# A change to a kernel

A Trainium2 kernel in Tile. Each change is traced through the code before it is run; then its result is given, and at the end why.

## The inputs

From the reference program:

~~~python
D_MODEL = 1024
BATCH = 1
SEQ = 2048
DEPTH = 1
MEM_LEN = 256
HEAD_DIM = 64
CHUNK = 128
A_GROUPS = 4
A_WIDTH = D_MODEL // 2
A_GROUP_W = A_WIDTH // A_GROUPS
SWA_HEADS = 4
SWA_KV_HEADS = 2
SWA_WIDTH = SWA_HEADS * HEAD_DIM
SWA_KV_WIDTH = SWA_KV_HEADS * HEAD_DIM
WINDOW = 128
MEM_HEADS = 4
MEM_WIDTH = MEM_HEADS * HEAD_DIM
MIX_WIDTH = A_WIDTH + SWA_WIDTH + MEM_WIDTH
IN_WIDTH = 2 * A_WIDTH + SWA_WIDTH + 2 * SWA_KV_WIDTH + MEM_WIDTH + MIX_WIDTH
N_BUCKETS = 32
MAX_DISTANCE = 128
EPS = 1e-6
NEG = -1e30
kernel_name = "hymba_gmlp_swa_sink_memxattn_layer"
_drawn_inputs = setup_inputs
def setup_inputs(seed: int = 0) -> dict:
    key = jax.random.key(seed)
    ks = jax.random.split(key, 16)
    f32 = jnp.float32
    x = jax.random.normal(ks[0], (BATCH, SEQ, D_MODEL), f32)
    mem = jax.random.normal(ks[1], (BATCH, MEM_LEN, D_MODEL), f32)
    pre_norm_g = 1.0 + 0.05 * jax.random.normal(ks[2], (DEPTH, D_MODEL), f32)
    post_norm_g = 1.0 + 0.05 * jax.random.normal(ks[3], (DEPTH, D_MODEL), f32)
    mem_norm_g = 1.0 + 0.05 * jax.random.normal(ks[4], (DEPTH, D_MODEL), f32)
    w_in = jax.random.normal(ks[5], (DEPTH, D_MODEL, IN_WIDTH), f32) * D_MODEL ** -0.5
    w_mem_kv = jax.random.normal(ks[6], (DEPTH, D_MODEL, 2 * MEM_WIDTH), f32) * D_MODEL ** -0.5
    v_norm_g = 1.0 + 0.05 * jax.random.normal(ks[7], (DEPTH, A_WIDTH), f32)
    v_norm_b = 0.02 * jax.random.normal(ks[8], (DEPTH, A_WIDTH), f32)
    w_spatial = jax.random.normal(ks[9], (DEPTH, A_GROUPS, CHUNK, CHUNK), f32) * CHUNK ** -0.5
    b_spatial = 1.0 + 0.1 * jax.random.normal(ks[10], (DEPTH, A_GROUPS, CHUNK), f32)
    attn_sinks = 0.5 * jax.random.normal(ks[11], (DEPTH, SWA_HEADS), f32)
    rel_bias = 0.5 * jax.random.normal(ks[12], (N_BUCKETS, SWA_HEADS), f32)
    w_out = jax.random.normal(ks[13], (DEPTH, MIX_WIDTH, D_MODEL), f32) * MIX_WIDTH ** -0.5
    return {"x": x, "mem": mem, "pre_norm_g": pre_norm_g, "post_norm_g": post_norm_g,
            "mem_norm_g": mem_norm_g, "w_in": w_in, "w_mem_kv": w_mem_kv,
            "v_norm_g": v_norm_g, "v_norm_b": v_norm_b, "w_spatial": w_spatial,
            "b_spatial": b_spatial, "attn_sinks": attn_sinks, "rel_bias": rel_bias,
            "w_out": w_out}
def setup_inputs(seed=0):
    import zlib
    import numpy as np
    out = dict(_drawn_inputs(seed))
    spreads = {}
    factors = {'mem_norm_g': 8.0,
     'v_norm_g': 16.544,
     'v_norm_b': 42.891,
     'attn_sinks': 64.0,
     'b_spatial': 5.411,
     'rel_bias': 8.0}
    for name, (base, spread) in spreads.items():
        noise = np.random.default_rng([zlib.crc32(name.encode()), seed]).standard_normal(out[name].shape)
        drawn = base * np.exp(spread * noise) if base else spread * noise
        out[name] = __import__('jax').numpy.asarray(drawn.astype(out[name].dtype))
    for name, factor in factors.items():
        out[name] = (out[name] * factor).astype(out[name].dtype)
    return out
~~~

## The kernel

This version passes the check below. Parts that the changes do not touch are left out, as marked.

~~~python
import math
from contextlib import ExitStack
import concourse.bass as bass
import concourse.tile as tile
from concourse import mybir
from concourse.masks import make_identity
from concourse._compat import with_exitstack
F32 = mybir.dt.float32
F32R = mybir.dt.float32r
AF = mybir.ActivationFunctionType
ALU = mybir.AluOpType
AX = mybir.AxisListType
P = 128
D = 1024
KC = D // P
SEQ = 2048
TS = 512
NT = SEQ // TS
MEM = 256
EPS = 1e-6
NEG = -1e30
SCRATCH = 1024
SCALE = 64 ** -0.5
U_V, U_SV, U_K, U_Q, U_MQ, U_Z, U_U, U_O, U_MK, U_MV = 0, 4, 5, 6, 8, 10, 18, 22, 30, 32
N_UNITS = 34
W_OPS = ("B11", "B21", "B22", "T1", "T2", "T3", "T4")
STORE_AFTER = 6
LATE = ((U_Z + 6, 0), (U_Z + 7, 0), (U_V, 1), (U_V + 1, 1), (U_V + 2, 1))
TURN_SLOT = 30
PRE = 28
N_SLOTS = (36, 84, 28, 84)
BASE = tuple(sum(N_SLOTS[:t]) + PRE * (t + 1) for t in range(NT))
NEXT_STATS = (-8, 18, -23)
LOADS = (((24, (0,), "xk"), (25, (1,), "xk"), (30, (2, 3), "S0"), (30, (4, 5), "S1"), (35, (6,), "e"), (36, (7,), "e")),
         ((60, (0, 1, 2, 3), "pT"), (61, (4,), "oh"), (61, (5,), "bcs"), (62, (6,), "xk"), (63, (7,), "xk")),
         ((4, (0,), "xk"), (9, (1,), "xk"), (17, (2,), "xk"), (19, (3,), "xk"),
          (22, (4,), "xk"), (25, (5,), "xk"), (28, (6,), "xk"), (31, (7,), "xk")))
MAKES = ((32, 33, 35, 36, 38, 39, 41, 42), (66, 68, 70, 72, 76, 79, 85, 88), (20, 22, 24, 26, 29, 31, 33, 35))
A_SLOTS = ((14, 5, 8, 13, 38, 8, 11),) + ((7, 5, 8, 13, 28, 7, 10),) * 3
H_AT = ((0, 1), (2, 3), (2, 3), (0, 1))
SPARE = 4
LAST_SEQ = (("T1", 0), ("B21", 0), ("T1", 1), ("B22", 0), ("B21", 1), ("T1", 2),
            ("B22", 1), ("B21", 2), ("T1", 3), ("B22", 2), ("B21", 3), ("B22", 3))
FIRST_OPS = ("B11", "T2", "T3", "T4")
SEQ_A = tuple((op, g) for op in FIRST_OPS for g in range(4)) + LAST_SEQ
MIX_SLOTS = ((55, 60), (57, 62), (59, 64), (63, 68), (65, 70), (69, 74), (71, 76), (75, 80))
W_ORDER = ("B11", "T1", "B22", "T3", "T2", "B21", "T4")
WO_SLOTS = ((5, 8, 11, 14, 17, 20, 29), (36, 42, 47, 53, 58, 64, 69))
T_SLOTS = ((0, 2), (0, 21), (1, -6), (1, 8))
H_START = -14
@with_exitstack
def kernel_body(
    ctx: ExitStack,
    tc: tile.TileContext,
    x: bass.AP,
    xT: bass.AP,
    mem: bass.AP,
    memT: bass.AP,
    wst: bass.AP,
    cols: bass.AP,
    gpost: bass.AP,
    wspT: bass.AP,
    bsp: bass.AP,
    sinks: bass.AP,
    rel: bass.AP,
    hot: bass.AP,
    out: bass.AP,
):
    nc = tc.nc
    PSUM = bass.MemoryType.PSUM
    hp = ctx.enter_context(tc.tile_pool(name="hp", bufs=1))
    wp = ctx.enter_context(tc.tile_pool(name="wp", bufs=4))
    phase = ctx.enter_context(ExitStack())
    cp = phase.enter_context(tc.tile_pool(name="cp", bufs=1))
    sp = phase.enter_context(tc.tile_pool(name="sp", bufs=2))
    tiny = phase.enter_context(tc.tile_pool(name="tiny", bufs=2))
    ps_mm = ctx.enter_context(tc.tile_pool(name="ps_mm", bufs=4, space=PSUM))
    ps_t = ctx.enter_context(tc.tile_pool(name="ps_t", bufs=4, space=PSUM))
    dram = ctx.enter_context(tc.tile_pool(name="dram", bufs=1, space=bass.MemoryType.DRAM))
    ctx.enter_context(tc.manual_schedule(engines={mybir.EngineType.PE, mybir.EngineType.SP}))
    def f32(ap):
        return ap.bitcast(F32)
    aside = []
    def split(hi, lo, src, lo_engine=None, urgent=False):
        a = nc.scalar.copy(hi, src)
        b = (lo_engine or nc.vector).tensor_tensor(lo, src, f32(hi), ALU.subtract)
        if urgent:
            given["scalar"], given["vector"] = a, b
    given = {}
    def behind_given():
        edges = ExitStack()
        for ins in given.values():
            edges.enter_context(tc.issue_after(ins.ins))
        return edges
# ... lines 95 to 105 left out
    hs = [hp.tile([P, 2, 4, TS], F32R, name=f"hs{i}") for i in range(4)]
    spare = {}
    def new_spare(half, raw=False):
        name = f"s4{'ab'[half]}"
        spare[half] = hp.tile([P, 2, D], F32 if raw else F32R, tag=name, name=name)
        return spare[half]
    def pair_of(w):
        return w.rearrange("p s n -> p (s n)").rearrange("p (i s n) -> p i s n", i=2, s=2)
    def at_slot(i, s, k):
        return hs[i][:, s, k] if i < 4 else spare[k // 2][:, s, k % 2 * TS : k % 2 * TS + TS]
    def h(t, s, k):
        return at_slot(H_AT[t][k // 4], s, k % 4)
    def quarter(i, n):
        return hs[i][:, :, 2 * n : 2 * n + 2, :].rearrange("p s k n -> p s (k n)")
    ring = [wp.tile([P, 2, D], F32R, name=f"ring{i}", bufs=1) for i in range(3)]
    spare_ring = new_spare(0)
    free = ring + [spare_ring]
    in_use = {}
    split_d = dram.tile([U_O, P, 2, D], F32, name="split_d")
    stored_at = {u: 1 if u < U_SV else 0 for u in range(U_O)}
    tu_d, tz_d = (dram.tile([4, P, D], F32, name=f"t{n}_d") for n in "uz")
    hsum_d = [{n: dram.tile([4, P, TS], F32, name=f"hd_{n}_{p}") for n in ("S1", "S3", "S4")} for p in range(2)]
    hraw_d = [dram.tile([KC, P, TS], F32, name=f"hraw_{t}") if t in (1, 2) else None for t in range(NT)]
    vhat_d = dram.tile([NT, 4, P, TS], F32, name="vhat_d")
    wo_d = {op: dram.tile([2, P, 2, D], F32, name=f"wo_{op}") for op in W_OPS}
    yd = dram.tile([NT, KC, P, TS], F32, name="yd")
    ys2_d = dram.tile([4, P, TS], F32, name="ys2_d")
    made, stores = set(), []
    def raw_tile(name, shape=(P, D)):
        return wp.tile(list(shape), F32, tag="wraw", name=name, bufs=3)
    def piece_of(op, g, n=1):
        src, c = {"B11": (wst[U_U : U_U + 4], 0), "B21": (wst[U_U : U_U + 4], 1), "B22": (wst[U_Z : U_Z + 4], 1),
                  "T1": (tu_d, 0), "T4": (tu_d, 1), "T3": (tz_d, 0), "T2": (tz_d, 1)}[op]
        return src[g : g + n][:, :, c * 512 : c * 512 + 512].rearrange("u p n -> p u n")
    def load_unit(i):
        u, t = order[i][:2]
        if u == "A":
            raws[i] = raw_tile(f"wraw_a{t}", (P, 2, TS))
            (op, g), (op2, g2) = SEQ_A[2 * t : 2 * t + 2]
            if op == op2:
# ... lines 146 to 150 left out
        if u in wo_d or t > stored_at.get(u, 0):
            return
        raws[i] = raw_tile(f"wraw_{t}_{u}")
        for c in (slice(0, 512), slice(512, D)) if i == 0 else (slice(0, D),):
            nc.sync.dma_start(raws[i][:, c], wst[u][:, c])
            yield
    def split_unit(i):
# ... lines 158 to 160 left out
        if i not in raws:
            nc.sync.dma_start(f32(w), wo_d[u][t] if u in wo_d else split_d[u])
            return
        raw = raws.pop(i)
        if u == "A":
            w = pair_of(w)
            with behind_given():
                split(w[:, :, 0], w[:, :, 1], raw, nc.vector)
            return
        for c in (slice(0, 512), slice(512, D)) if i == 0 else (slice(0, D),):
            if i == 0:
                split(w[:, 0, c], w[:, 1, c], raw[:, c])
                continue
            with behind_given() if (u, t) in LATE else ExitStack():
                split(w[:, 0, c], w[:, 1, c], raw[:, c], nc.vector)
        if stored_at.get(u) == t:
            stores.append((i, u, w))
# ... lines 178 to 199 left out
    def rms_rstd(ss, n, eps, name, tag=""):
        c = ss.shape[-1]
        a = tiny.tile([P, c], F32, tag=f"rs_a{c}", name=f"rsa_{name}")
        nc.vector.tensor_scalar(a, ss, 1.0 / n, eps, ALU.mult, ALU.add)
        r = tiny.tile([P, c], F32, tag=f"rs_r{c}{tag}", name=f"rsr_{name}")
        nc.gpsimd.tensor_tensor(r, a, mhalf[:, :c], ALU.pow)
        return r
    ident = cp.tile([P, P], F32, name="ident")
    make_identity(nc, ident)
    turn = sp.tile([P, P], F32, tag="L", name="turn", bufs=4)
    nc.gpsimd.memset(turn, 0.0)
    nc.gpsimd.affine_select(turn, turn, [[1, P]], ALU.not_equal, 1.0, base=1 - P, channel_multiplier=1)
    mhalf = tiny.tile([P, 4], F32, tag="mhalf", name="mhalf", bufs=1)
    nc.vector.memset(mhalf, -0.5)
    colt = tiny.tile([P, 24], F32, tag="colt", name="colt", bufs=1)
    nc.scalar.dma_start(colt, cols)
    rel_t = tiny.tile([33, 4], F32, tag="rel_t", name="rel_t", bufs=1)
    hot_t = sp.tile([33, 383], F32, tag="xk", name="hot_t", bufs=2)
    nc.scalar.dma_start(rel_t, rel)
    nc.scalar.dma_start(hot_t, hot)
    warm = ps_t.tile([P, P], F32, tag="t", name="warm")
    for _ in range(8):
        nc.tensor.matmul(warm, ident, ident, start=True, stop=True)
    g_pre, g_mem = colt[:, 0:8], colt[:, 8:16]
    def first_stats():
        ss = tiny.tile([P, 4], F32, tag="ss", name="ss_0")
        for i in range(4):
            if i % 2 == 0:
                xp = sp.tile([P, 2, D], F32, tag="pT", name=f"xp_{i}", bufs=1)
            xs = xp[:, i % 2, :]
            nc.sync.dma_start(xs, x[i * P : (i + 1) * P, :])
            nc.scalar.activation(xs, xs, AF.Square, accum_out=ss[:, i : i + 1])
            if i < 3:
                yield
        yield rms_rstd(ss, D, EPS, "x0", "x")
    rstd_d = dram.tile([NT, TS], F32, name="rstd_d")
    def next_stats(t):
        r = {}
        parts = tiny.tile([P, 2, 4], F32, tag="ss2", name=f"ss2_{t}")
        def load(n):
            i, c = divmod(n, 2)
            r[n] = sp.tile([P, TS], F32, tag="xk", name=f"xs_{t}_{n}", bufs=2)
            rows = x[t * TS : (t + 1) * TS].rearrange("(p i) d -> p i d", i=4)
            nc.sync.dma_start(r[n], rows[:, i, c * 512 : c * 512 + 512])
        def square(n):
            i, c = divmod(n, 2)
            with behind_given():
                nc.scalar.activation(r[n], r[n], AF.Square, accum_out=parts[:, c, i : i + 1])
        def rstd():
            ss = tiny.tile([P, 4], F32, tag="ss", name=f"ss_{t}")
            nc.vector.tensor_tensor(ss, parts[:, 0], parts[:, 1], ALU.add)
            r["rstd"] = rms_rstd(ss, D, EPS, f"x{t}", "x")
        def to_dram():
            nc.sync.dma_start(rstd_d[t].rearrange("(p i) -> p i", i=4), r["rstd"])
        def from_dram():
            late["bcs", t] = sp.tile([P, TS], F32, tag="bcs", name=f"bcs_{t}", bufs=2)
            nc.sync.dma_start(late["bcs", t], rstd_d[t : t + 1].broadcast_to([P, TS]))
# ... lines 257 to 262 left out
    def along(rstd, t):
        bc = ps_t.tile([P, TS], F32, tag="t", name=f"bc_{t}")
        for i in range(4):
            nc.tensor.matmul(bc[:, i * P : (i + 1) * P], rstd[:, i : i + 1].broadcast_to([P, P]),
                             ident, start=True, stop=True)
        bcs = sp.tile([P, TS], F32, tag="bcs", name=f"bcs_{t}", bufs=2)
        nc.vector.tensor_copy(bcs, bc)
        return bcs
    def first_h(xk, k):
        g = g_pre[:, k : k + 1]
        hi = h(0, 0, k)
        if k == 0:
            nc.scalar.mul(hi[:, 0:256], xk[:, 0:256], g)
            nc.vector.tensor_scalar(hi[:, 256:TS], xk[:, 256:TS], g, None, ALU.mult)
        else:
            nc.scalar.mul(hi, xk, g)
        nc.vector.scalar_tensor_tensor(h(0, 1, k), xk, g, f32(hi), ALU.mult, ALU.subtract)
    raw_x = {}
    def load_x(t, ks, tag):
        if len(ks) == 1:
            raw_x[t, ks[0]] = sp.tile([P, TS], F32, tag=tag, name=f"xk_{t}_{ks[0]}", bufs={"oh": 1, "e": 3}.get(tag, 2))
            nc.sync.dma_start(raw_x[t, ks[0]], xT[t, ks[0]])
            return
        a = sp.tile([P, len(ks), TS], F32, tag=tag, name=f"xj_{t}_{ks[0]}", bufs=1)
        step = ks[1] - ks[0]
        nc.sync.dma_start(a, xT[t, ks[0] : ks[-1] + 1 : step].rearrange("k p n -> p k n"))
        for i, k in enumerate(ks):
            raw_x[t, k] = a[:, i]
    def make_h(t, k):
        xk = raw_x.pop((t, k))
        with behind_given():
            nc.vector.scalar_tensor_tensor(xk, xk, g_pre[:, k : k + 1], late["bcs", t],
                                           ALU.mult, ALU.mult)
            split(h(t, 0, k), h(t, 1, k), xk)
            if t < 3:
                nc.scalar.dma_start(hraw_d[t][k], xk)
    late = {}
    def group(w, t, tag, pool=None, scaled=True, end=None):
        ps = (pool or ps_mm).tile([P, TS], F32, tag="t" if pool else "mm", name=f"g_{tag}")
        n = 0
        for k in range(KC):
            for wi, hi in ((0, 0), (0, 1), (1, 0)):
                nc.tensor.matmul(ps, w[:, wi, k * P : (k + 1) * P], h(t, hi, k),
                                 start=(n == 0), stop=(n == 3 * KC - 1))
                n += 1
            if k % 2 and k < KC - 1:
                slot()
        if end:
            end()
        if t == 0 and scaled:
            sc = sp.tile([P, TS], F32, tag="a", name=f"sc_{tag}", bufs=3)
            nc.vector.tensor_tensor(sc, ps, late["bcs"], ALU.mult)
            ps = sc
        return ps
    wsp = cp.tile([P, 4, P], F32, name="wsp")
    bsp_t = sp.tile([P, 512], F32, tag="xk", name="bsp_t", bufs=2)
    sink_bc = tiny.tile([P, 4], F32, tag="sink_bc", name="sink_bc", bufs=1)
    ones = sp.tile([P, P], F32, tag="L", name="ones", bufs=4)
    addend = cp.tile([P, 4, P], F32, name="addend")
    g_v = tiny.tile([P, 4], F32, tag="g_v", name="g_v", bufs=1)
    bias = cp.tile([P, 4, 256], F32, name="bias")
    vec_d = dram.tile([4, 383], F32, name="vec_d")
    def load_constants():
        nc.sync.dma_start(wsp, wspT)
        nc.sync.dma_start(bsp_t, bsp.broadcast_to([P, 512]))
        nc.sync.dma_start(sink_bc, sinks.broadcast_to([P, 4]))
        nc.vector.memset(ones, 1.0)
        nc.vector.tensor_scalar(g_v, colt[:, 16:20], 0.5, None, ALU.mult)
        nc.gpsimd.affine_select(wsp, wsp, [[0, 4], [1, P]], ALU.is_ge, 0.0, base=0, channel_multiplier=-1)
    def bias_constants():
        ad = ps_t.tile([P, 4, P], F32, tag="t", name="ad")
        nc.tensor.matmul(ad, ones, wsp, start=True, stop=True)
        for g in range(4):
            nc.vector.scalar_tensor_tensor(addend[:, g, :], ad[:, g, :], colt[:, 20 + g : 21 + g],
                                           bsp_t[:, g * P : (g + 1) * P], ALU.mult, ALU.add)
        nc.vector.tensor_scalar(addend, addend, 0.5, None, ALU.mult)
    def bias_vector():
        bv = ps_t.tile([4, 383], F32, tag="t", name="bv")
        nc.tensor.matmul(bv, rel_t, hot_t, start=True, stop=True)
        bvs = sp.tile([4, 383], F32, tag="e", name="bvs", bufs=3)
        nc.scalar.copy(bvs, bv)
        nc.scalar.dma_start(vec_d, bvs)
    def bias_rows():
        src = bass.AP(tensor=vec_d.tensor, offset=vec_d.offset, ap=[[1, P], [383, 4], [1, 256]])
        late["rows"] = sp.tile([P, 4, 256], F32, tag="O", name="bias_rows", bufs=1)
        nc.sync.dma_start(late["rows"], src)
    def bias_turned():
        for i in range(2):
            hs = slice(2 * i, 2 * i + 2)
            bt = ps_t.tile([P, 2, 256], F32, tag="t", name=f"bt_{i}")
            nc.tensor.matmul(bt, turn, late["rows"][:, hs, :], start=True, stop=True)
            nc.scalar.copy(bias[:, hs, :], bt)
    MK = cp.tile([P, 4, 2, MEM], F32R, name="MK")
    MV = cp.tile([P, 2, 4, 2, 64], F32R, name="MV")
    def prep_memory():
        mts = []
        for i in range(2):
            mts.append(sp.tile([P, 4, MEM], F32, tag=f"S{2 + i}", name=f"mt_{i}", bufs=1))
            nc.sync.dma_start(mts[i], memT[:, 4 * i : 4 * i + 4, :])
        ssm = tiny.tile([P, 2], F32, tag="ssm", name="ssm", bufs=1)
        for i in range(2):
            ms = raw_tile(f"ms_{i}")
            nc.sync.dma_start(ms, mem[i * P : (i + 1) * P, :])
            nc.scalar.activation(ms, ms, AF.Square, accum_out=ssm[:, i : i + 1])
# ... lines 367 to 375 left out
    def memory_along():
        bc = ps_t.tile([P, MEM], F32, tag="t", name="bc_mem")
        for i in range(2):
            nc.tensor.matmul(bc[:, i * P : (i + 1) * P], late["rstd_mem"][:, i : i + 1].broadcast_to([P, P]),
                             ident, start=True, stop=True)
        late["bcs_mem"] = sp.tile([P, MEM], F32, tag="oh", name="bcs_mem", bufs=1)
        nc.scalar.mul(late["bcs_mem"], bc, SCALE)
    def project_memory(mT, slot):
        for u in range(4):
            w = weight_unit((U_MK if u < 2 else U_MV) + u % 2, 0)
            ps = ps_mm.tile([P, MEM], F32, tag="mm", name=f"gm_{u}")
# ... lines 387 to 396 left out
            if u < 2:
                mks = sp.tile([P, MEM], F32, tag="e", name=f"mks_{u}", bufs=3)
# ... lines 399 to 404 left out
            else:
                mvs = sp.tile([P, MEM], F32, tag="e", name=f"mvs_{u}", bufs=3)
                nc.scalar.copy(mvs, ps)
                late[u] = mvs
    def turn_values(u):
        tp = ps_mm.tile([P, 2, 2, 64], F32, tag="mm", name=f"mvt_{u}")
        for i in range(2):
            nc.tensor.transpose(tp[:, i].rearrange("p a b -> p (a b)"), late[u][:, i * P : (i + 1) * P], ident)
        hs = slice(2 * (u - 2), 2 * (u - 2) + 2)
        for i in range(2):
            r, hi = late["rstd_mem"][:, i : i + 1], MV[:, i, hs, 0, :]
            nc.scalar.mul(hi, tp[:, i], r)
            nc.vector.scalar_tensor_tensor(MV[:, i, hs, 1, :], tp[:, i], r, f32(hi), ALU.mult, ALU.subtract)
    keys = {}
    carry = cp.tile([P, 2, 2, P], F32R, name="carry")
    SV = cp.tile([P, 5, 2, 2, 64], F32R, name="SV")
    def split_heads(ps, tag, shape_tag):
        S = sp.tile([P, 2, TS], F32R, tag=shape_tag, name=f"S_{tag}", bufs=1)
        for e in range(2):
            src = ps[64 * e : 64 * e + 64, :]
            nc.scalar.copy(S[0:64, e, :], src)
            nc.vector.tensor_tensor(S[64:128, e, :], src, f32(S[0:64, e, :]), ALU.subtract)
        return S
    def queue_aside(scalar, vector):
        given["scalar"], given["vector"] = scalar, vector
        with tc.issue_after(scalar.ins), tc.issue_after(vector.ins):
            for f in aside.pop(0) if aside else ():
                f()
    def normalise(p, den):
        r = nc.vector.reciprocal(den, den)
        for e in range(p.shape[1]):
            last = nc.scalar.mul(p[:, e, :], p[:, e, :], den[:, e : e + 1])
        queue_aside(last, r)
    def window_unit(t, c, S, O, done):
# ... lines 439 to 441 left out
        Lc = sp.tile([P, 4, P + 4], F32, tag="L", name=f"Lc_{tag}", bufs=4)
        nm = tiny.tile([P, 4], F32, tag="nm4", name=f"nm_{tag}")
        den = tiny.tile([P, 4], F32, tag="den4", name=f"den_{tag}")
        nc.vector.tensor_copy(Lc[:, :, P], sink_bc)
        for kv in range(2):
            hs = slice(2 * kv, 2 * kv + 2)
            lg = ps_t.tile([P, 2, 256], F32, tag="t", name=f"l_{tag}_{kv}")
# ... lines 449 to 455 left out
            L = sp.tile([P, 2, 256], F32, tag="L", name=f"L_{tag}_{kv}", bufs=4)
            nc.vector.scalar_tensor_tensor(L, lg, scale, bias[:, hs, :], ALU.mult, ALU.add)
            nc.vector.tensor_tensor(Lc[:, hs, :P], L[:, :, 0:P], L[:, :, P:], ALU.max)
        nc.vector.tensor_reduce(nm, Lc[:, :, : P + 1], axis=AX.X, op=ALU.max, negate=True)
        for h in range(4):
            nc.scalar.activation(Lc[:, h, : P + 1], Lc[:, h, : P + 1], AF.Exp, bias=nm[:, h : h + 1],
# ... lines 462 to 464 left out
        tp = ps_t.tile([P, 4, P], F32, tag="t", name=f"tp_{tag}")
        for h in range(4):
            nc.tensor.transpose(tp[:, h, :], Lc[:, h, :P], ident)
        both = sp.tile([P, 2, 2, 4, P], F32R, tag="pT", name=f"pT_{tag}", bufs=1)
        own, prev = both[:, 0], both[:, 1]
        split(own[:, 0], own[:, 1], tp, urgent=True)
        if not first:
            for s in range(2):
# ... lines 473 to 477 left out
        o = ps_t.tile([P, 2, 256], F32, tag="t", name=f"o_{tag}")
# ... lines 479 to 484 left out
        oh = sp.tile([64, 2, 256], F32, tag="oh", name=f"oh_{tag}", bufs=1)
# ... lines 486 to 491 left out
    def memory_unit(t, h, cc, S, O, done):
        tag = f"c{t}_{h}_{cc}"
        lg = ps_t.tile([P, 2, 256], F32, tag="t", name=f"l_{tag}")
# ... lines 495 to 499 left out
        p = sp.tile([P, 2, 256], F32, tag="L", name=f"L_{tag}", bufs=4)
        nm = tiny.tile([P, 2], F32, tag="nm", name=f"nm_{tag}", bufs=4)
        den = tiny.tile([P, 2], F32, tag="den", name=f"den_{tag}", bufs=4)
        nc.vector.tensor_reduce(nm, lg, axis=AX.X, op=ALU.max, negate=True)
        if t == 0:
            nc.vector.tensor_tensor(nm, nm, late["rstd"][:, 2 * cc : 2 * cc + 2], ALU.mult)
# ... lines 506 to 511 left out
        tp = ps_t.tile([P, 2, 256], F32, tag="t", name=f"tp_{tag}")
# ... lines 513 to 515 left out
        if cc == 0:
            pTs[h] = sp.tile([P, 2, 2, 2, 256], F32R, tag="pT", name=f"pT_{tag}", bufs=1)
        pT = pTs[h]
        split(pT[:, 0, :, cc], pT[:, 1, :, cc], tp, urgent=True)
        yield
        if cc == 0:
            return
        o = ps_t.tile([P, TS], F32, tag="t", name=f"o_{tag}")
# ... lines 524 to 526 left out
        oh = sp.tile([64, TS], F32, tag="oh", name=f"oh_{tag}", bufs=1)
# ... lines 528 to 531 left out
    def gelu(ps, tag, G, scale=1.0):
        given["scalar"] = nc.scalar.activation(G, ps, AF.Gelu_apprx_tanh, scale=scale)
        return G
    def silu2(ps, tag, out_tag, bufs):
        G = sp.tile([P, TS], F32, tag=out_tag, name=f"Z_{tag}", bufs=bufs)
        given["scalar"] = nc.scalar.activation(G, ps, AF.Tanh, scale=0.5)
        given["vector"] = nc.vector.scalar_tensor_tensor(G, G, 1.0, ps, ALU.add, ALU.mult)
        return G
    tick, stores_due = [0], []
    def store_later(dst, src, slots=STORE_AFTER):
        stores_due.append((tick[0] + slots, dst, src))
    def flush_stores(everything=False):
        for s in [s for s in stores_due if everything or s[0] <= tick[0]]:
            stores_due.remove(s)
            nc.sync.dma_start(s[1], s[2])
    def minus(out, a, b):
        nc.vector.tensor_tensor(out, a, b, ALU.subtract)
    def halves(f, *args):
        return [lambda half=half: f(*args, half) for half in range(2)]
    def weight_operands(j):
        r = {}
        places = ((lambda: quarter(0, 0), lambda: quarter(0, 1), lambda: quarter(1, 0), lambda: quarter(1, 1),
                   lambda: new_spare(0), lambda: new_spare(1), lambda: spare[0]),
                  (lambda: spare[1], lambda: spare[0]) * 4)[j]
        def load(block):
            r[block] = raw_tile(f"wo_{block}_{j}")
            nc.sync.dma_start(r[block], wst[U_O + {"11": 0, "21": 2, "12": 4, "22": 6}[block] + j])
        def operand(op, raw):
            w = places[W_ORDER.index(op)]()
            with behind_given():
                for c in (slice(0, 512), slice(512, D)):
                    split(w[:, 0, c], w[:, 1, c], r[raw][:, c])
            store_later(wo_d[op][j], f32(w), 4)
        def difference(new, a, b, at):
            r[new] = r[at]
            for c in (slice(0, 512), slice(512, D)):
                nc.vector.tensor_tensor(r[new][:, c], r[a][:, c], r[b][:, c], ALU.subtract)
        work = [[lambda: operand("B11", "11"), lambda: difference("T1", "12", "11", "11")],
                [lambda: operand("T1", "T1")],
                [lambda: operand("B22", "22"), lambda: difference("T3", "22", "12", "12")],
                [lambda: operand("T3", "T3"), lambda: difference("T2", "22", "T1", "22")],
                [lambda: operand("T2", "T2")],
                [lambda: operand("B21", "21"), lambda: difference("T4", "21", "T2", "21")],
                [lambda: operand("T4", "T4")]]
        for block, s in zip(("11", "12", "22", "21"), ((-1, 0, 0, 16), (30, 30, 33, 56))[j]):
            yield s, lambda block=block: load(block)
        for s, fs in zip(WO_SLOTS[j], work):
            for f in fs:
                yield s, f
    def weight_sums(g):
        r = {}
        def load():
            if g < 2:
                both = new_spare(1, raw=True)
                r["u"], r["z"] = both[:, 0], both[:, 1]
            else:
                r["u"], r["z"] = (raw_tile(f"t{n}_{g}") for n in "uz")
            nc.sync.dma_start(r["u"], wst[U_U + g])
            nc.sync.dma_start(r["z"], wst[U_Z + g])
        def difference(into, i, a, ia, b, ib):
            c = [slice(512 * x, 512 * x + 512) for x in (i, ia, ib)]
            nc.vector.tensor_tensor(r[into][:, c[0]], r[a][:, c[1]], r[b][:, c[2]], ALU.subtract)
        def store():
            store_later(tu_d[g], r["u"], 2)
            store_later(tz_d[g], r["z"], 2)
        s = T_SLOTS[g][1]
        yield s, load
        for n, x in enumerate((("u", 0, "z", 0, "u", 0), ("z", 0, "z", 1, "z", 0),
                               ("z", 1, "z", 1, "u", 0), ("u", 1, "u", 1, "z", 1))):
            yield s + 6 + 2 * n, lambda x=x: difference(*x)
        yield s + 12, store
    def first_sums():
        def some(k, s, tags):
            r = {}
            def load():
                if k:
                    both = sp.tile([P, 2, 2, TS], F32, tag="pT", name="ya_0", bufs=1)
                    r["11"], r["21"] = both[:, 0], both[:, 1]
                    r["22"] = sp.tile([P, 2, TS], F32, tag="O", name="ya_1", bufs=1)
                else:
                    for i, block in enumerate(("11", "21", "22")):
                        r[block] = sp.tile([P, 2, TS], F32, tag=f"S{i + 1}", name=f"ya_{block}", bufs=1)
                for block, x in r.items():
                    t, k0 = int(block[0]) - 1, 4 * (int(block[1]) - 1) + k
                    nc.sync.dma_start(x, yd[t, k0 : k0 + 2].rearrange("k p n -> p k n"))
            def combine(into, a, b):
                for half in range(2):
                    nc.vector.tensor_tensor(r[into][:, half], r[a][:, half], r[b][:, half], ALU.subtract)
# ... lines 620 to 625 left out
    def mix(t, g, vg, a):
        pg = ps_t.tile([P, 4, P], F32, tag="t", name=f"sg_{t}_{g}")
        for i in range(4):
            nc.tensor.matmul(pg[:, i, :], vg[:, i, :], wsp[:, g, :], start=True, stop=True)
        nc.vector.scalar_tensor_tensor(a.rearrange("p (a b) -> p a b", a=4), pg, g_v[:, g : g + 1],
                                       addend[:, g, None, :].broadcast_to([P, 4, P]), ALU.mult, ALU.add)
    def set_a(p):
# ... lines 633 to 636 left out
        def ahead(t, g):
            vg[t, g] = sp.tile([P, 4, P], F32, tag="L", name=f"vg_{t}_{g}", bufs=4)
            nc.sync.dma_start(vg[t, g], vhat_d[t, :, :, g * P : (g + 1) * P].rearrange("i p c -> p i c"))
        def spatial(t, g):
            gate[t, g] = sp.tile([P, TS], F32, tag="a", name=f"a_{t}_{g}", bufs=3)
            mix(t, g, vg.pop((t, g)), gate[t, g])
            if t == t1:
                times(U[g], gate[t, g])
# ... lines 645 to 662 left out
        held = {}
        c1 = [sp.tile([P, 2, TS], F32, tag=f"S{i}", name=f"c1_{p}_{i}", bufs=1) for i in range(2)]
        c1 = [c1[g // 2][:, g % 2] for g in range(4)]
        u2 = sp.tile([P, 4, TS], F32, tag="KK", name=f"u2_{p}", bufs=1)
        u3 = {}
        def keep_c1(g, bank):
            nc.scalar.copy(c1[g], bank)
        def keep_u2(g, bank):
            nc.scalar.copy(u2[:, g], bank)
        def keep_u3(g, bank):
            if g % 2 == 0:
                both = sp.tile([P, 2, TS], F32, tag=f"S{2 + g // 2}", name=f"u3_{p}_{g}", bufs=1)
                u3[g], u3[g + 1] = both[:, 0], both[:, 1]
            nc.scalar.copy(u3[g], bank)
        U = {}
        def times(x, y):
            nc.vector.tensor_tensor(x, x, y, ALU.mult)
        def keep_u(g, bank):
            if g == 2:
                both = sp.tile([P, 2, TS], F32, tag="O", name=f"U_{p}", bufs=1)
                U[2], U[3] = both[:, 0], both[:, 1]
            if g < 2:
                U[g] = sp.tile([P, TS], F32, tag="ZB", name=f"U_{p}_{g}", bufs=2)
            gelu(bank, f"u{t1}_{g}", U[g])
        def added(x, bank):
            nc.vector.tensor_tensor(x, bank, x, ALU.add)
            return x
        def end_z1(g, bank):
            times(U[g], silu2(added(u3[g], bank), f"z{t1}_{g}", "G", 2))
            store_later(yd[t1, g], U[g], 6)
        def end_u0(g, bank):
            gelu(added(c1[g], bank), f"u{t0}_{g}", c1[g])
            times(c1[g], gate[t0, g])
        def end_z0(g, bank):
            times(c1[g], silu2(added(u2[:, g], bank), f"z{t0}_{g}", "G", 2))
            store_later(yd[t0, g], c1[g], 6)
        X = [ps_mm.tile([P, TS], F32, tag="mm", name=f"X{g}_{p}") for g in range(4)]
# ... lines 700 to 702 left out
        Y, Z = {}, {}
        lasts = {"T1": end_z1, "B21": end_u0, "B22": end_z0}
        for n in range(16, 28):
            op, g = SEQ_A[n]
            if op == "T1":
                Y[g] = ps_mm.tile([P, TS], F32, tag="mm", name=f"Y{g}_{p}")
            if op == "B21":
                Z[g] = ps_t.tile([P, TS], F32, tag="t", name=f"Z{g}_{p}")
            product(n, Z if op == "B21" else Y, op != "B22", lasts[op])
    def h_sums(p):
        (a, b), (c, d) = H_AT[2 * p], H_AT[2 * p + 1]
        r = {}
        bcs, e, G, xk, ax = ("bcs", 2), ("e", 3), ("G", 2), ("xk", 2), ("a", 3)
        def raw(name, k, tag, bufs):
            t, kk = 2 * p + int(name[0]) - 1, 4 * (int(name[1]) - 1) + k
            r[name, k] = sp.tile([P, TS], F32, tag=tag, name=f"h{name}_{p}_{k}", bufs=bufs)
            nc.sync.dma_start(r[name, k], xT[t, kk] if t == 0 else hraw_d[t][kk])
        def whole(name, slot, k, tag, bufs):
            r[name, k] = sp.tile([P, TS], F32, tag=tag, name=f"h{name}_{p}_{k}", bufs=bufs)
            nc.vector.tensor_tensor(r[name, k], f32(at_slot(slot, 0, k)), f32(at_slot(slot, 1, k)), ALU.add)
        def scaled(name, slot, k):
            x, kk = r[name, k], 4 * (int(name[1]) - 1) + k
            with behind_given():
                nc.vector.scalar_tensor_tensor(x, x, g_pre[:, kk : kk + 1], late["bcs"], ALU.mult, ALU.mult)
                split(at_slot(slot, 0, k), at_slot(slot, 1, k), x)
        def combine(into, x, y, k, op, name):
            nc.vector.tensor_tensor(r[into, k], r[x, k], r[y, k], op)
            if name:
                store_later(hsum_d[p][name][k], r[into, k], 2)
        def operand(name, slot, k):
            with behind_given():
                split(at_slot(slot, 0, k), at_slot(slot, 1, k), r[name, k])
        homes = (((xk, xk, bcs, e), (e, e, ax, bcs), (xk, xk, G, G), (e, e, bcs, e)),
                 ((xk, ax, e, bcs), (xk, ax, e, bcs), (G, ax, e, bcs), (G, e, e, bcs)))[p]
        for k in range(4):
            s = (H_START + 9 * k, 2 + 7 * k)[p]
            for n, name in enumerate(("11", "12", "21", "22")):
                if p and n > 1:
                    yield s + n + 2, lambda k=k, n=n, name=name: whole(name, (c, d)[n - 2], k, *homes[k][n])
                else:
                    yield s + n // 2, lambda k=k, n=n, name=name: raw(name, k, *homes[k][n])
            if p == 0:
                yield s + 5, lambda k=k: scaled("11", a, k)
# ... lines 746 to 751 left out
        def load(name, k, tag, bufs):
            r[name, k] = sp.tile([P, TS], F32, tag=tag, name=f"hr{name}_{p}_{k}", bufs=bufs)
            nc.sync.dma_start(r[name, k], hsum_d[p][name][k])
        yield (H_START + 8, 24)[p], lambda: (new_spare(0), new_spare(1))
        for name, slot, tags, s in (("S3", c, (bcs, e, bcs, e), (30, 32, 34, 36)),
                                    ("S1", a, (G, e, G, e), (40, 41, 43, 44)),
                                    ("S4", SPARE, (xk, xk, bcs, xk), (49, 50, 51, 57))):
            for k in range(4):
                yield s[k], lambda k=k, name=name, tags=tags: load(name, k, *tags[k])
                yield s[k] + 6, lambda k=k, name=name, slot=slot: operand(name, slot, k)
    def y_operand(src, slot, s, tag):
        r = {}
        def load():
            r[0] = sp.tile([P, 4, TS], F32, tag=tag, name=f"yr_{slot}", bufs=1)
            nc.sync.dma_start(r[0], src.rearrange("k p n -> p k n"))
        def operand(k):
            split(at_slot(slot, 0, k), at_slot(slot, 1, k), r[0][:, k], nc.vector)
        yield s, load
        for k in range(4):
            yield s + 5 + k, lambda k=k: operand(k)
    jobs, stages, at = {}, {}, [0]
    def load_operand(op, i):
        for j in range(2):
            there = wo_d[op][j]
            if i == SPARE:
                nc.sync.dma_start(f32(spare[j]), there)
                continue
            nc.sync.dma_start(f32(hs[i][:, :, 2 * j : 2 * j + 2, :]), there.rearrange("p s (k n) -> p s k n", k=2))
    def add_jobs(t, pairs):
        for s, job in pairs:
            assert BASE[t] + s >= at[0], (t, s)
            jobs.setdefault(BASE[t] + s, []).append(job)
    def slot():
        tick[0] += 1
        flush_stores()
        for job in jobs.pop(at[0], []):
            job()
        for stage, f in sorted(stages.pop(at[0], []), key=lambda x: x[0]):
            f()
        at[0] += 1
    def attention(t, SB, SC, O, ZB):
        def out_tile(name):
            if name not in O:
                O[name] = sp.tile([P, 2, TS], F32, tag="O", name=f"O{name}_{t}", bufs=1)
            return O[name]
        def finish(name, k, z):
            for i in range(2):
                nc.vector.scalar_tensor_tensor(ZB[z + i], O[name][:, i, :], 0.5, ZB[z + i], ALU.mult, ALU.mult)
                store_later(yd[t, k + i], ZB[z + i], 4)
        def unit(n):
            if n < 4:
                return window_unit(t, n, SB, out_tile("B"), (lambda: finish("B", 4, 0)) if n == 3 else (lambda: None))
            i, cc = divmod(n - 4, 2)
            return memory_unit(t, i, cc, SC[i // 2], lambda: out_tile("C"),
                               (lambda: finish("C", 6, 2)) if n == 11 else (lambda: None))
        running = {}
        def stage(first, n):
            if first:
                running[n] = unit(n)
            next(running[n], None)
# ... lines 812 to 818 left out
    def next_h(t):
        add_jobs(t, ((NEXT_STATS[t] + s, job) for s, job in next_stats(t + 1)))
        for s, ks, tag in LOADS[t]:
            add_jobs(t, [(s, lambda ks=ks, tag=tag: load_x(t + 1, ks, tag))])
        for k in range(KC):
            add_jobs(t, [(MAKES[t][k], lambda k=k: make_h(t + 1, k))])
    for t in range(NT):
        if t + 1 < NT:
            next_h(t)
        for g in range(4):
            if T_SLOTS[g][0] == t:
                add_jobs(t, weight_sums(g))
        if t == 1:
# ... lines 832 to 841 left out
        vps = [ps_mm.tile([P, TS], F32, tag="mm", name=f"v_{t}_{i}") for i in range(4)]
        if t == 0:
            xj = []
            for j in range(4):
                xj.append(sp.tile([P, 2, TS], F32, tag=f"S{j}", name=f"xj_{j}", bufs=1))
# ... lines 847 to 880 left out
        for i in range(4):
            G = sp.tile([P, TS], F32, tag=("G", "ZB")[i // 2], name=f"G_v{t}_{i}", bufs=2)
            gelu(vps[i], f"v{t}_{i}", G, 1.0 if t else late["rstd"][:, i : i + 1])
            st = tiny.tile([P, 4, 6], F32, tag="st", name=f"st_{t}_{i}")
            mv = tiny.tile([P, 4, 2], F32, tag="mv", name=f"mv_{t}_{i}")
# ... lines 886 to 890 left out
            nb = tiny.tile([P, 4], F32, tag="nb", name=f"nb_{t}_{i}")
# ... lines 892 to 896 left out
        KK = keys[t] = sp.tile([P, 2, 2, P + TS], F32R, tag="KK", name=f"KK_{t}", bufs=1)
        if t == 0:
            zero = sp.tile([P, 256], F32, tag="oh", name="zero", bufs=1)
# ... lines 900 to 905 left out
        def rstd_along():
            if t == 0:
                late["bcs"] = along(late["rstd"], t)
                late["rstd_q"] = tiny.tile([P, 4], F32, tag="rstd_q", name="rstd_q", bufs=1)
                nc.vector.tensor_scalar(late["rstd_q"], late["rstd"], SCALE, None, ALU.mult)
        svs = group(weight_unit(U_SV, t), t, f"sv{t}", ps_t, end=rstd_along)
        if t > 0:
            ps, svs = svs, sp.tile([P, TS], F32, tag="e", name=f"svs_{t}", bufs=3)
# ... lines 914 to 923 left out
        def values():
            tp = ps_t.tile([P, 4, 2, 64], F32, tag="t", name=f"svt_{t}")
            for c in range(4):
                nc.tensor.transpose(tp[:, c].rearrange("p a b -> p (a b)"), svs[:, c * P : (c + 1) * P], ident)
            split(SV[:, 1:5, :, 0, :], SV[:, 1:5, :, 1, :], tp)
        add_jobs(t, [(-2 if t == 0 else -4, values)])
        q0 = group(weight_unit(U_Q, t), t, f"q{t}_0", scaled=False)
        SB, SC, O, ZB = [split_heads(q0, f"q{t}_0", "S0")], [], {}, {}
# ... lines 932 to 935 left out
        attention(t, SB, SC, O, ZB)
        def slotted(u, tag, scaled=True):
            return group(weight_unit(u, t), t, tag, scaled=scaled)
        SB.append(split_heads(slotted(U_Q + 1, f"q{t}_1", False), f"q{t}_1", "S1"))
# ... lines 940 to 945 left out
        def gate_bc(i):
            ps = slotted(U_Z + 4 + i, f"z{t}_{4 + i}")
            ZB[i] = silu2(ps, f"z{t}_{4 + i}", *(("a", 3) if i > 1 else ("ZB", 2)))
            slot()
# ... lines 950 to 962 left out
    unused = [w for w in ring if all(w is not x for x in T2)][0]
    flush_stores(True)
    phase.close()
    p2 = ctx.enter_context(tc.tile_pool(name="p2", bufs=1))
    tiny2 = ctx.enter_context(tc.tile_pool(name="tiny2", bufs=2))
    gpost_bc = p2.tile([P, D], F32, name="gpost_bc")
    mhalf2 = tiny2.tile([P, 4], F32, tag="mhalf2", name="mhalf2", bufs=1)
    nc.vector.memset(mhalf2, -0.5)
    def rows(w):
        return lambda s, k: w[:, s, k, :]
    def pieces(ws):
        return lambda s, k: ws[k // 2][:, s, (k % 2) * 512 : (k % 2) * 512 + 512]
    def slot_rows(i):
        return lambda s, k: at_slot(i, s, k)
    ctx.enter_context(tc.manual_schedule(engines={getattr(mybir.EngineType, e) for e in ("PE", "SP", "DVE", "Activation", "Pool")}))
    lo, hi = slice(0, 512), slice(512, D)
    yraw, yops, held = {}, {}, {}
    PLACES = ({"11": 0, "12": 1, "21": 2, "22": 3, "S3": 4}, {"11": 1, "12": 0, "21": 2, "22": 3, "S1": 4})
    def load_y(n, p):
        yraw[n, p] = p2.tile([P, 4, TS], F32, tag=f"y{PLACES[p][n]}", name=f"y{n}_{p}")
        src = yd[2 * p + int(n[0]) - 1, 4 * (int(n[1]) - 1) : 4 * int(n[1])]
        nc.sync.dma_start(yraw[n, p], src.rearrange("k p n -> p k n"))
    def combine(new, a, op, b, p, half, into=None):
        ks = slice(2 * half, 2 * half + 2)
        if (new, p) not in yraw:
            yraw[new, p] = yraw[into, p] if into else p2.tile([P, 4, TS], F32, tag=f"y{PLACES[p][new]}", name=f"y{new}_{p}")
        nc.vector.tensor_tensor(yraw[new, p][:, ks], yraw[a, p][:, ks], yraw[b, p][:, ks], op)
    y_halves = [p2.tile([P, 2, 2, TS], F32R, name=f"yop_{i}") for i in range(3)]
    y_halves.append(unused.rearrange("p s (k n) -> p s k n", k=2))
    n_yops = [0]
    def rounded(name, p, half):
        if half == 0:
            if p == 1 and name in ("12", "S4"):
                yops[name, p] = [hs[2 if name == "12" else 0][:, :, 2 * n : 2 * n + 2, :] for n in range(2)]
            else:
                yops[name, p] = y_halves[2 * (n_yops[0] % 2) :][:2]
                n_yops[0] += 1
        nc.scalar.copy(yops[name, p][half][:, 0], yraw[name, p][:, 2 * half : 2 * half + 2])
    def rest(name, p, half):
        w = yops[name, p][half]
        nc.vector.tensor_tensor(w[:, 1], yraw[name, p][:, 2 * half : 2 * half + 2], f32(w[:, 0]), ALU.subtract)
    def squares(o, c, ss, col):
        junk = p2.tile([P, 512], F32, tag="junk", name="junk")
        nc.scalar.activation(junk, o[:, c], AF.Square, accum_out=ss[:, col : col + 1])
    def times_g(o, c):
        nc.vector.tensor_tensor(o[:, c], o[:, c], gpost_bc[:, c], ALU.mult)
    n_xr = [0]
    def residual_load(t, m):
        if n_xr[0] % 4 == 3:
            xr = p2.tile([P, D], F32, tag="xr", name=f"xr_{t}_{m}")
        else:
            xr = raw_tile(f"xr_{t}_{m}")
        n_xr[0] += 1
        nc.sync.dma_start(xr, x[t * TS + m * P : t * TS + (m + 1) * P, :])
        held["xr", t, m] = xr
    def residual_pair(t, m, place):
        xr = p2.tile([P, 2, D], F32, tag=f"y{place}", name=f"xr_{t}_{m}")
        rows2 = x[t * TS + m * P : t * TS + (m + 2) * P]
        nc.sync.dma_start(xr, rows2.rearrange("(i p) d -> p i d", i=2))
        held["xr", t, m], held["xr", t, m + 1] = xr[:, 0], xr[:, 1]
    def first_half(ss_of, p, m, col):
        s = ss_of[p][m][:, col : col + 1]
        nc.vector.tensor_scalar(s, s, 1.0 / D, EPS, ALU.mult, ALU.add)
    def row_scale(ss, col, t, m):
        a = tiny2.tile([P, 1], F32, tag="a1", name=f"a1_{t}_{m}", bufs=4)
        nc.vector.scalar_tensor_tensor(a, ss[:, col : col + 1], 1.0 / D, ss[:, 1 - col : 2 - col], ALU.mult, ALU.add)
        r = tiny2.tile([P, 1], F32, tag="r1", name=f"r1_{t}_{m}", bufs=4)
        nc.gpsimd.tensor_tensor(r, a, mhalf2[:, 0:1], ALU.pow)
        held["r", t, m] = r
    def rows_end(o, t, m, c=slice(0, D)):
        xr = held["xr", t, m]
        held["out", t, m] = into = xr if t < 2 else o
        nc.vector.scalar_tensor_tensor(into[:, c], o[:, c], held["r", t, m], xr[:, c], ALU.mult, ALU.add)
    def rows_out(t, m, c=slice(0, D), queue=None):
        (queue or nc.sync).dma_start(out[t * TS + m * P : t * TS + (m + 1) * P, c], held["out", t, m][:, c])
    work = {}
    def at(step, f, *args):
        work.setdefault(step, []).append((f, args))
    A, B = {}, {"T2": pieces(T2), "B11": slot_rows(1), "T3": slot_rows(3)}
    def weights(op, i):
        load_operand(op, i)
        B[op] = slot_rows(i)
    def y_split(name, p, *steps):
        for n, s in enumerate(steps):
            at(s, rounded, name, p, n)
            at(s, rest, name, p, n)
    def y_sum(new, a, op, b, p, into, *steps):
        for n, s in enumerate(steps):
            at(s, combine, new, a, op, b, p, n, into)
# ... lines 1052 to 1087 left out
    def end_of(rows_of, ss_of, p, t, m, s):
        at(s, lambda: rows_end(rows_of[p][m], t, m))
        at(s + 1, lambda: rows_out(t, m))
# ... lines 1091 to 1106 left out
    def do_work(step, now):
        for f, args in work.pop(step, []):
            if (f is rounded) == now:
                f(*args)
            else:
                work.setdefault(step, []).append((f, args))
    def product(a, w, banks, first):
        for m in range(4):
            n = 0
            for k in range(4):
                for s, v in ((0, 0), (0, 1), (1, 0)):
                    nc.tensor.matmul(banks[m], a(s, k)[:, m * P : (m + 1) * P], w(v, k),
                                     start=first and n == 0, stop=n == 11, skip_group_check=not first)
                    n += 1
            yield m
    def y_rows(name, p):
        if p == 0 and name in ("11", "S2"):
            return slot_rows(0 if name == "11" else 2)
        if p == 1 and name in ("12", "S4"):
            return slot_rows(2 if name == "12" else 0)
        w = yops[name, p]
        return lambda s, k: w[k // 2][:, s, k % 2]
# ... lines 1129 to 1131 left out
    for p in range(2):
        ta, tb = 2 * p, 2 * p + 1
        oa = osa[p] = [p2.tile([P, D], F32, tag=f"oa{m}", name=f"oa{m}_{p}") for m in range(4)]
        ob = osb[p] = [p2.tile([P, D], F32, tag=f"ob{m}", name=f"ob{m}_{p}") for m in range(4)]
        sa = ssa[p] = [tiny2.tile([P, 2], F32, tag=f"ssa{m}", name=f"ssa{m}_{p}") for m in range(4)]
        sb = ssb[p] = [tiny2.tile([P, 2], F32, tag=f"ssb{m}", name=f"ssb{m}_{p}") for m in range(4)]
# ... lines 1138 to 1141 left out
        X = Y = None
        for name, w in steps_of[p]:
            first = name in ("11", "12", "S1") or (p, name) == (1, "22")
            if name in ("12", "S1"):
                Y = [ps_mm.tile([P, 512], F32, tag="mm", name=f"Y{m}_{p}_{name}") for m in range(4)]
            elif first:
                X = [ps_t.tile([P, 512], F32, tag="t", name=f"X{m}_{p}_{name}") for m in range(4)]
            banks = Y if name in ("12", "S1", "S4") else X
            for m in product(y_rows(name, p), B[w], banks, first):
                c = banks[m]
                if (p, name) in keep:
                    o, cs = keep[p, name]
                    nc.scalar.copy(o[m][:, cs], c)
                do_work(step, True)
                scaled = []
                for os, ss, cs in ends.get((p, name), ()):
# ... lines 1158 to 1166 left out
                def scales(p=p, name=name, m=m, ta=ta, tb=tb, sa=sa, sb=sb, scaled=scaled):
                    if (p, name) == (1, "S3"):
                        first_half(ssb, 1, m, 1)
                    if (p, name) in ((0, "22"), (1, "S3")):
                        row_scale(sb[m], 0, tb, m)
                    elif (p, name) == (0, "S4"):
                        row_scale(sa[m], 1, ta, m)
                    elif (p, name) == (1, "12"):
                        row_scale(sa[m], 0, ta, m)
                    for o, cs in scaled:
                        times_g(o, cs)
# ... lines 1178 to 1188 left out
_ORDER = ["x", "xT", "mem", "memT", "wst", "cols", "gpost", "wspT", "bsp", "sinks", "rel", "hot"]
# ... lines 1190 to 1203 left out
def kernel(**inputs):
# ... lines 1205 to 1211 left out
    def by_rows(w):
        return w.reshape(KC, P, w.shape[1]).transpose(1, 0, 2)
    def channels(w, c0):
        return by_rows(w[:, c0 : c0 + P]).reshape(P, D)
    def row_pairs(w, c0, j):
        return by_rows(w[:, c0 : c0 + 512])[:, 2 * j : 2 * j + 2].reshape(P, D)
# ... lines 1218 to 1223 left out
    def column(v):
        return v.reshape(-1, P).T
# ... lines 1226 to 1242 left out
    args = [nc.dram_tensor(n, v.shape, mybir.dt.from_np(v.dtype), kind="ExternalInput").ap()
            for n, v in arrays.items()]
    args.append(nc.dram_tensor("out", (SEQ, D), F32, kind="ExternalOutput").ap())
    with tile.TileContext(nc, schedule_with_timeline_sim=True) as tc:
        kernel_body(tc, *args)
    r = run_bass_kernel_spmd(nc, [arrays], core_ids=[0])
    return r.results[0]["out"].reshape(1, SEQ, D)
~~~

## The check

Each version is built for the chip and then run in the instruction-level simulator with its race detector on. The run must end, and the outputs must be finite and agree with the reference within bounds. A version can fail by a data race, a semaphore race, a deadlock, NaN or inf, wrong values, a read of memory that it has not written, or a refusal by the build. The simulator fills memory that was never written with NaN and refuses most reads of bytes that still belong to an earlier tile. Tile gives a tile its slot at its first write; tiles of one tag take their slots in the order in which the code first writes them, while other ready work may be reordered; a deadlock over slots is found when the kernel is built.

## Change 1, to the kernel above

~~~diff
--- before.py
+++ after.py
@@ -46,7 +46,7 @@
 MIX_SLOTS = ((55, 60), (57, 62), (59, 64), (63, 68), (65, 70), (69, 74), (71, 76), (75, 80))
 W_ORDER = ("B11", "T1", "B22", "T3", "T2", "B21", "T4")
 WO_SLOTS = ((5, 8, 11, 14, 17, 20, 29), (36, 42, 47, 53, 58, 64, 69))
-T_SLOTS = ((0, 2), (0, 21), (1, -6), (1, 8))
+T_SLOTS = ((0, 28), (1, -20), (1, -10), (1, 5))
 H_START = -14
 @with_exitstack
 def kernel_body(
@@ -315,7 +315,7 @@
             ps = sc
         return ps
     wsp = cp.tile([P, 4, P], F32, name="wsp")
-    bsp_t = sp.tile([P, 512], F32, tag="xk", name="bsp_t", bufs=2)
+    bsp_t = sp.tile([P, 512], F32, tag="a", name="bsp_t", bufs=3)
     sink_bc = tiny.tile([P, 4], F32, tag="sink_bc", name="sink_bc", bufs=1)
     ones = sp.tile([P, P], F32, tag="L", name="ones", bufs=4)
     addend = cp.tile([P, 4, P], F32, name="addend")
~~~

### Trace

1. The hunks, in order.
 - `T_SLOTS` goes from `((0, 2), (0, 21), (1, -6), (1, 8))` to `((0, 28), (1, -20), (1, -10), (1, 5))`. It moves the four `weight_sums` job lists. Touched: tag `s4b` and `spare[1]` for g 0 and 1, tag `wraw` (3 slots) for g 2 and 3, DRAM tiles `tu_d` and `tz_d`, and the SP order.
 - `bsp_t` leaves tag `xk` (2 slots) for tag `a` (3 slots), both in `sp`. The shape stays [P, 512] F32.

2. Slot numbers. `BASE = tuple(sum(N_SLOTS[:t]) + PRE * (t + 1) ...)` gives 28, 92, 204, 260. Each trip has 28 slots before its base, so trip 1 begins at 64. `weight_sums` loads at s, subtracts at s+6, 8, 10, 12 and queues the stores at s+12. `store_later` with 2 ticks makes them go out at s+14, and `flush_stores()` runs before the jobs of a slot.
 - g 0: load 56, differences 62 to 68, stores 70 (before: 30, stores 44).
 - g 1: load 72, differences 78 to 84, stores 86 (before: 49, 63).
 - g 2: load 82, stores 96 (before: 86, 100).
 - g 3: load 97, stores 111 (before: 100, 114).

3. Does `assert BASE[t] + s >= at[0]` trip? The smallest for t = 1 is 92 - 20 = 72, against 64 when the jobs are added. For t = 0 it is 56, against at most 28 at that point. Neither trips. As a cross-check of trip starts, `NEXT_STATS[2] = -23` gives 181 against a trip 2 start of 176.

4. Do g 0 and g 1 overlap in `s4b`, which has one buffer? g 0's last readers are the stores at 70; g 1 first writes at 72. On SP the loads are written after the stores, and Tile waits for the release. The g 0 stores wait only on subtractions fed by g 0's own loads, so no cycle forms.

5. Who else makes a spare half? `h_sums` does `new_spare(0), new_spare(1)` at `H_START + 8` = -6. Its p = 0 list belongs to slots around trip 1, though the adding line is left out. That puts it at 86, the same slot as g 1's stores. Could the new tile come before g 1's last read? `slot()` runs `flush_stores()` first. The queueing at slot 84 has tick 85, so the due tick is 87, which is the tick during slot 86. The stores are written first, then the new tiles are made. In the printed lines the first write of that half is an `S4` operand at 49 + 6 or later, slot 147.

6. Does the dictionary end right? `spare[1]` is set at 56, 72, then 86, so `at_slot(SPARE, ...)` sees the F32R tile of `h_sums`. Had g 1 run after 86, it would have replaced it. `weight_operands` needs quarters of `hs[0]` and `hs[1]` before `MAKES[2]` refills them, so it falls in trip 2, far later.

7. `wraw` for g 2: two of three slots held from 82 to 96. For t = 1 only V units are loaded raw before the "A" units, because `stored_at` is 0 for the rest. Seven units fill the 28 slots before the base, four each, so the V units compute over 64 to 80 and their splits are written by then. The load at 82 waits for readers already written. g 3 at 97 follows g 2's stores at 96. The raw tiles of the "A" units come next; how far ahead they load is partly left out (`load_unit`), but both holds end earlier than before (111 against 114), so they get more room.

8. Are `tu_d` and `tz_d` written before `piece_of` reads them? The first T operand is A unit 2, after the 36 slots that follow 92, minus the prefetch. All four stores are out by 111, and g 3, the latest, has moved earlier. g 0 and g 1 moved later, but to 70 and 86, ahead of the g 3 store that the combined reads already needed.

9. `bsp_t` in tag `a`. Writer: `nc.sync.dma_start(bsp_t, ...)` in `load_constants`. Reader: `bias_constants`, same Python object. Both calls are in lines left out. Size 2 KiB equals the other `a` tiles, so no space grows.

10. Can tag `a` run out? In trip 0 it holds `sc_sv0` (until `values` at slot 26), `sc_k0`, and later `sc_z0_4`, `sc_z0_5`, `sc_z0_6`, `ZB[2]`, `sc_z0_7`, `ZB[3]`. With `bsp_t` alive beside `sc_sv0` and `sc_k0` the count is three, which fits. At z7 the count is `ZB[2]`, its `sc`, and `ZB[3]`: three without `bsp_t`. A fourth would be a fault only if `bias_constants` came after z7. It also reads `ones`, in the four-slot tag `L` that attention cycles, and `bsp_t` formerly shared two `xk` slots with loads at 52 and 53, which both suggest an early call. No printed line places it late.

11. Tag `xk` loses a tile, so the trip 0 loads have fewer waits.

12. Weighing. No certain fault appears. The riskiest access is the g 1 store at slot 86, closed by the first write of the new half coming later. The remaining doubt is the unseen place of `bias_constants` against `ZB[3]`, a possible slot deadlock. The forecast is that the version passes.

Verdict before the run: it passes the check (chance of passing: 83 in 100).

### Result

The version passed the check. It also gave the right result on a Trainium2 chip.

## Why change 1 passed

A near version deadlocked:

~~~text
DeadlockException: Deadlock detected!
Tile tz_1_1774 (needed by I-1776, InstDMACopy from kernel.py::586) is waiting for a slot of tag 'wraw' of pool 'wp' (bufs=3); all of that tag's slots are held by tu_0_1600, tu_1_1773, tz_0_1601.
If the tiles on a line above must be live at the same time, raise bufs= for their tag or give some of them another tag.
  line 1242, in kernel: with tile.TileContext(nc, schedule_with_timeline_sim=True) as tc:
~~~

From that version to this one:

~~~diff
--- before.py
+++ after.py
@@ -47,5 +47,5 @@
 W_ORDER = ("B11", "T1", "B22", "T3", "T2", "B21", "T4")
 WO_SLOTS = ((5, 8, 11, 14, 17, 20, 29), (36, 42, 47, 53, 58, 64, 69))
-T_SLOTS = ((1, -12), (1, -4), (1, 6), (1, 15))
+T_SLOTS = ((0, 28), (1, -20), (1, -10), (1, 5))
 H_START = -14
 @with_exitstack
@@ -582,5 +582,9 @@
         r = {}
         def load():
-            r["u"], r["z"] = (raw_tile(f"t{n}_{g}") for n in "uz")
+            if g < 2:
+                both = new_spare(1, raw=True)
+                r["u"], r["z"] = both[:, 0], both[:, 1]
+            else:
+                r["u"], r["z"] = (raw_tile(f"t{n}_{g}") for n in "uz")
             nc.sync.dma_start(r["u"], wst[U_U + g])
             nc.sync.dma_start(r["z"], wst[U_Z + g])
~~~

The tightest place is tag `wraw` of pool `wp`, three slots. Each `weight_sums` job list with raw tiles holds two from its load at s to its stores at s+14. SP runs in the written order, so a load waiting for a slot that only a later-written store frees never starts. That rule follows from `manual_schedule` over SP and from the near run's message.

The near version's loads fall at slots 80, 88, 98 and 107, its stores at 94, 102, 112 and 121. At 88 group 1 asks for two tiles while group 0 keeps two until 94. Four do not fit three slots: `tz_1` waits while `tu_0`, `tz_0` and `tu_1` hold them, exactly the message's list.

Here g 0 and g 1 use `new_spare(1, raw=True)`, one `s4b` tile each, over 56 to 70 and 72 to 86. Of the four `weight_sums` lists, only g 2 (82 to 96) and g 3 (97 to 111) use `wraw`. Group 2's stores are written one slot before group 3's load, so `weight_sums` never holds more than two. The overlap of g 1 and g 2 is harmless, because their tags differ. At slot 86 `flush_stores()` writes g 1's stores before a `new_spare` job there could run.

The trace in hindsight. Step 7, on the windows of step 2, decided it: g 3 loads at 97, after g 2's stores at 96. Step 5 has a false number: "a `S4` operand at 49 + 6 or later, slot 147" is for k = 0, which goes to `spare[0]`. `s4b` takes k = 2 and 3, so its first `S4` write is 51 + 6, slot 149; in the lines left out, `operand("11", SPARE, k)` writes it earlier, at slot 105, which is still after 86, so the order is unchanged. The remaining numbers recount correctly. Step 7's "four each" is a guess: `group` prints three `slot()` calls. Step 8's "36 slots that follow 92" is inferred too; `N_SLOTS[1]` is 84. Steps 5 and 6 place `h_sums` and `weight_operands` by inference, and step 10 the `bias_constants` call. The build settles the slot doubt about `bsp_t` and `ZB[3]`.

To carry over. When timed load jobs with slot-delayed stores move on a manually ordered queue, list each hold from load to last store, per tag, and check that no load needs a slot freed only by a store written after it.
